# A change to a kernel

A Trainium2 kernel in raw Bass. Each change is traced through the code before it is run; then its result is given, and at the end why.

## The inputs

From the reference program:

~~~python
D_MODEL = 1024
BATCH = 1
SEQ = 2048
DEPTH = 1
DEC_BATCH = 8
DEC_SEQ = 1
PAST_LEN = 4096
PAGE_SIZE = 128
HEAD_DIM = 64
CONV_WIDTH = D_MODEL // 4
CONV_K = 3
FOX_WIDTH = D_MODEL // 2
FOX_HEADS = FOX_WIDTH // HEAD_DIM
MEM_WIDTH = D_MODEL // 4
MEM_HEADS = MEM_WIDTH // HEAD_DIM
MEM_LEN = 256
MIX_WIDTH = CONV_WIDTH + FOX_WIDTH + MEM_WIDTH
D_FF = -(-8 * D_MODEL // (3 * 256)) * 256
Q_BLOCK = 128
EPS = 1e-6
IN_SIZES = (CONV_WIDTH, CONV_WIDTH, CONV_WIDTH, FOX_WIDTH, FOX_WIDTH, FOX_WIDTH, FOX_HEADS, MEM_WIDTH)
IN_WIDTH = sum(IN_SIZES)
kernel_name = "hymba_conv_fox_memory_decode_step"
_drawn_inputs = setup_inputs
def setup_inputs(seed: int = 0) -> dict:
    key = jax.random.key(seed)
    ks = jax.random.split(key, 24)
    n_pages = PAST_LEN // PAGE_SIZE
    n_pool = (DEC_BATCH * n_pages * 5) // 4
    f32 = jnp.float32
    nrm = lambda k, shape, s=1.0: jax.random.normal(k, shape, f32) * s
    page_table = jax.random.permutation(ks[0], n_pool)[:DEC_BATCH * n_pages].reshape(DEC_BATCH, n_pages).astype(jnp.int32)
    return {
        "x_prompt": nrm(ks[1], (BATCH, SEQ, D_MODEL)),
        "x_sample": nrm(ks[2], (DEC_BATCH, DEC_SEQ, D_MODEL)),
        "mem_prompt": nrm(ks[3], (BATCH, MEM_LEN, D_MODEL)),
        "cache_k": nrm(ks[4], (DEPTH, n_pool, PAGE_SIZE, FOX_HEADS, HEAD_DIM)),
        "cache_v": nrm(ks[5], (DEPTH, n_pool, PAGE_SIZE, FOX_HEADS, HEAD_DIM)),
        "cache_logf": jax.nn.log_sigmoid(2.0 + nrm(ks[6], (DEPTH, n_pool, PAGE_SIZE, FOX_HEADS), 1.0)),
        "state_conv": nrm(ks[7], (DEPTH, DEC_BATCH, CONV_K - 1, CONV_WIDTH)),
        "cache_mem_k": nrm(ks[8], (DEPTH, DEC_BATCH, MEM_LEN, MEM_HEADS, HEAD_DIM)),
        "cache_mem_v": nrm(ks[9], (DEPTH, DEC_BATCH, MEM_LEN, MEM_HEADS, HEAD_DIM)),
        "page_table": page_table,
        "norm1_g": 1.0 + nrm(ks[10], (DEPTH, D_MODEL), 0.1),
        "w_in": nrm(ks[11], (DEPTH, D_MODEL, IN_WIDTH), D_MODEL ** -0.5),
        "b_f": 2.0 + nrm(ks[12], (DEPTH, FOX_HEADS), 0.5),
        "conv_w": nrm(ks[13], (DEPTH, CONV_K, CONV_WIDTH), CONV_K ** -0.5),
        "mem_norm_g": 1.0 + nrm(ks[14], (DEPTH, D_MODEL), 0.1),
        "w_mem_kv": nrm(ks[15], (DEPTH, D_MODEL, 2 * MEM_WIDTH), D_MODEL ** -0.5),
        "out_norm_g": 1.0 + nrm(ks[16], (DEPTH, MIX_WIDTH), 0.1),
        "w_out": nrm(ks[17], (DEPTH, MIX_WIDTH, D_MODEL), MIX_WIDTH ** -0.5),
        "norm2_g": 1.0 + nrm(ks[18], (DEPTH, D_MODEL), 0.1),
        "w_gate": nrm(ks[19], (DEPTH, D_MODEL, D_FF), D_MODEL ** -0.5),
        "w_up": nrm(ks[20], (DEPTH, D_MODEL, D_FF), D_MODEL ** -0.5),
        "w_down": nrm(ks[21], (DEPTH, D_FF, D_MODEL), D_FF ** -0.5),
        "final_norm_g": 1.0 + nrm(ks[22], (D_MODEL,), 0.1),
    }
def setup_inputs(seed=0):
    import zlib
    import numpy as np
    out = dict(_drawn_inputs(seed))
    spreads = {}
    factors = {}
    for name, (base, spread) in spreads.items():
        noise = np.random.default_rng([zlib.crc32(name.encode()), seed]).standard_normal(out[name].shape)
        drawn = base * np.exp(spread * noise) if base else spread * noise
        out[name] = __import__('jax').numpy.asarray(drawn.astype(out[name].dtype))
    for name, factor in factors.items():
        out[name] = (out[name] * factor).astype(out[name].dtype)
    return out
~~~

## The kernel

This version passes the check below. Parts that the changes do not touch are left out, as marked.

~~~python
import itertools
from collections import namedtuple
from contextlib import ExitStack, contextmanager
import concourse.bass as bass
from concourse import mybir
F32 = mybir.dt.float32
F32R = mybir.dt.float32r
I32 = mybir.dt.int32
U32 = mybir.dt.uint32
ALU = mybir.AluOpType
ACT = mybir.ActivationFunctionType
AX = mybir.AxisListType
# ... lines 13 to 15 left out
P = 128
D = 1024
SEQ = 2048
HD = 64
CW = 256
FW = 512
MW = 256
FH = FW // HD
MH = MW // HD
MEM = 256
DB = 8
PAGES = 32
D_FF = 2816
DT = D // P
NT = SEQ // P
QCH = 4
FT = D_FF // P
PAIRS = FT // 2
# ... lines 34 to 42 left out
BLK = 512
# ... lines 44 to 67 left out
def alloc(ctx, nc):
# ... lines 69 to 71 left out
    def sb(name, shape, dt=F32):
        return ctx.enter_context(nc.sbuf_tensor(own_name(name), shape, dt))
    def ps(name, shape, dt=F32):
        return ctx.enter_context(nc.psum_tensor(own_name(name), shape, dt))
# ... lines 76 to 115 left out
def project_all(nc, c, io, scratch, dec, shared, common, key_pages, last_page, first_head, y_first):
    W = 428
    NB = 6
    RAWS, SPLIT, XS, OUTS, KEYS = 3, 5, 5, 4, 4
# ... lines 120 to 211 left out
        sb, psum = alloc(ctx, nc)
        h_hi = (c.halves[:].rearrange("p (d t) -> p d t", d=DT // 2), sb("h_hi", [P, DT // 2, 8 * P], F32R))
        h_lo = sb("h_lo", [P, DT, 8 * P], F32R)
        at = RAWS * 2 * W
        raw = common[:, 0:at].rearrange("p (r n) -> p r n", r=RAWS)
        hi, lo = sb("w_hi", [P, SPLIT, 2 * W], F32R), sb("w_lo", [P, SPLIT, 2 * W], F32R)
# ... lines 218 to 229 left out
        head_of, before = sb("head_of", [P, FH]), sb("tile_before", [P, NT, FH])
# ... lines 231 to 245 left out
        ps = psum("ps_proj", [P, 4, BLK])
# ... lines 247 to 251 left out
        kept = shared.o_t.rearrange("p b (e c) -> p (b e) c", e=2)
# ... lines 253 to 852 left out
def attend(nc, c, a, io, scratch, dec, key_of, cache, last_page, y_first, first_root):
    LAG = 3
    BANKS = 3
# ... lines 856 to 863 left out
        for after, item in work:
# ... lines 865 to 920 left out
        part, at = row_cols(head, i)
# ... lines 922 to 946 left out
    with ExitStack() as ctx:
        sb, psum = alloc(ctx, nc)
# ... lines 949 to 954 left out
        with stage(nc, names) as (block, s):
# ... lines 956 to 1154 left out
            def _(pe):
# ... lines 1156 to 1204 left out
                for n in range(SLOTS_ALL):
# ... lines 1206 to 1223 left out
                    if u:
# ... lines 1225 to 1227 left out
                        for r in range(QCH):
                            mm = pe.matmul(out[:, r * HD:(r + 1) * HD], a.o_t[:, k % 2, r * P:(r + 1) * P], c.fold[:], start=True, stop=True)
# ... lines 1230 to 1238 left out
            def _(act):
                def first_square(m):
                    at, width = first_groups[m]
# ... lines 1242 to 1324 left out
            def _(dve):
# ... lines 1326 to 1349 left out
                for n in range(SLOTS_ALL):
# ... lines 1351 to 1383 left out
                    if u:
                        k, parity = chunk_index[u.head, u.ch], u.head % 2
                        part = slice(QCH * u.ch, QCH * u.ch + QCH)
# ... lines 1387 to 1393 left out
def combine(nc, c, io, scratch, dec, first, y_first, first_root, stock, lead):
    N = NT + 1
    SAMP = NT
# ... lines 1397 to 1416 left out
    with ExitStack() as ctx:
        sb, psum = alloc(ctx, nc)
        xn, gain_t = sb("x_normed", [P, D]), c.gain_t
        ss_x, rstd_x = sb("x_sum_squares", [P, N]), sb("x_rstd", [P, N])
        w_hi, w_lo = sb("wo_hi", [P, DT, D], F32R), sb("wo_lo", [P, DT, D], F32R)
# ... lines 1422 to 1433 left out
        at = 0
        rows, at = stock[:, at:at + PW], at + PW
        own, at = stock[:, at:at + 4 * MW].rearrange("p (r i n) -> p r i n", r=2, i=2), at + 4 * MW
        state, at = stock[:, at:at + 3 * CW].rearrange("p (k n) -> p k n", k=3), at + 3 * CW
        weighted, at = stock[:, at:at + 3 * CW].rearrange("p (k n) -> p k n", k=3), at + 3 * CW
        own_head, at = stock[:, at:at + MW], at + MW
        pick = stock[:, at:at + DB * DB].rearrange("p (a b) -> p a b", a=DB)
        at = S1 * PART
        fox_rows, at = stock[:, at:at + FW], at + FW
        new_value, at = stock[:, at:at + FW], at + FW
        last, at = stock[:, at:at + 2 * CW], at + 2 * CW
        last_u, at = stock[:, at:at + CW], at + CW
        u = stock[:, at:at + 3 * CW].rearrange("p (k n) -> p k n", k=3)
        at = PARTS_END
        gate, at = stock[:, at:at + 2 * CW].rearrange("p (k n) -> p k n", k=2), at + 2 * CW
# ... lines 1449 to 1462 left out
        with stage(nc, names) as (block, s):
            w_in = (s.w_in0, s.w_in1, s.w_in2, s.w_in3)
            conv_in, y_in, x_in = (s.conv_in0, s.conv_in1), (s.y_in0, s.y_in1, s.y_in2), (s.x_in0, s.x_in1, s.x_in2)
            stored, h_stored = (s.st0, s.st1, s.st2), (s.h_st0, s.h_st1)
# ... lines 1467 to 1575 left out
            def _(pool):
# ... lines 1577 to 1586 left out
                def ahead_combos(g, half):
                    b11, b12, b21, b22 = weight_blocks(first[:, g])
# ... lines 1589 to 1593 left out
                        pool.tensor_tensor(t["t1"], b12, b11, ALU.subtract).then_inc(s.t_step, 1)
                        pool.tensor_tensor(t["t3"], b22, b12, ALU.subtract)
                    else:
                        pool.wait_ge(s.t_step, 2 * g + 1)
                        pool.tensor_tensor(t["t2"], b22, t["t1"], ALU.subtract).then_inc(s.t_step, 1)
                        pool.wait_ge(s.t_step, 2 * g + 2)
                        pool.tensor_tensor(t["t4"], b21, t["t2"], ALU.subtract)
# ... lines 1601 to 1660 left out
            def _(act):
# ... lines 1662 to 1669 left out
                def square(k):
# ... lines 1671 to 1678 left out
                    for m, (at, width) in enumerate(groups):
                        done = act.activation(junk[:, at:at + width], y[k % 3][:, at:at + width], ACT.Square, accum_out=ss[:, k, m:m + 1])
                    done.then_inc(s.squared, 1)
                def normalise(k):
# ... lines 1683 to 1685 left out
                    for m, (at, width) in enumerate(groups):
                        done = act.activation(yn[k % 2][:, at:at + width], y[k % 3][:, at:at + width], ACT.Copy, scale=rstd[:, k, m:m + 1])
# ... lines 1688 to 1734 left out
            def _(dve):
# ... lines 1736 to 1785 left out
                def sample_conv():
# ... lines 1787 to 1791 left out
                    for back in range(3):
                        done = dve.tensor_tensor(weighted[0:DB, back, :], state[0:DB, 2 - back, :], conv_w[0:DB, back, :], ALU.mult)
# ... lines 1794 to 1855 left out
            def _(pe):
                def turn(k):
# ... lines 1858 to 1878 left out
                def mem_values(r):
# ... lines 1880 to 1883 left out
                    for i in range(2):
                        b = 2 * r + i
                        for t in range(2):
                            mm = pe.matmul(ps_m[0:MH, i, :], dec.mem_scores[:, (2 * b + t) * MH:(2 * b + t + 1) * MH], mem_v[:, b, t, :],
                                           start=(t == 0), stop=(t == 1))
                    mm.then_inc(s.m_made, 1)
                def own_sums(r):
# ... lines 1891 to 1893 left out
                    for i in range(2):
                        b = 2 * r + i
                        mm = pe.matmul(ps_s[0:DB, 0, :], pick[0:MH, b, :], own[0:MH, r % 2, i, :], start=(b == 0), stop=(b == DB - 1))
                    mm.then_inc(s.added, 1)
                def sample_products():
                    pe.wait_ge(s.y_lo, 2 * N)
                    for e in range(2):
                        cols = slice(e * BLK, (e + 1) * BLK)
                        out = ps_y[0:LOW_ROWS + DB, SAMP % 2, cols]
                        for d in range(DT):
# ... lines 1904 to 1910 left out
                            mm = pe.matmul(out, both, w_lo[:, d, cols], start=False, stop=(d == DT - 1))
                        mm.then_inc(s.made, 1)
                turn(0)
                for k in range(N):
# ... lines 1915 to 1919 left out
                    for d in range(DT):
                        if k == 0:
                            pe.wait_ge(s.w_lo, d + 1)
# ... lines 1923 to 1926 left out
                        if d == (4 if k else 6) and k + 1 < N:
                            turn(k + 1)
                        for e in range(2):
                            cols = slice(e * BLK, (e + 1) * BLK)
                            out = ps_y[0:rows_of(k), k % 2, cols]
                            y_hi, y_lo = y_part(k, 0, d, d + 1)[:, 0], y_part(k, 1, d, d + 1)[:, 0]
                            pe.matmul(out, y_hi, w_hi[:, d, cols], start=(d == 0), stop=False)
                            pe.matmul(out, y_hi, w_lo[:, d, cols], start=False, stop=False)
                            mm = pe.matmul(out, y_lo, w_hi[:, d, cols], start=False, stop=(d == DT - 1))
                    mm.then_inc(s.made, 1)
                    if k == 3:
                        pe.wait_ge(s.picked, DB + 1)
                        pe.wait_ge(s.summed, 1)
# ... lines 1940 to 1942 left out
                            own_sums(k - FIRST - 1)
                        if k < FIRST + ROUNDS:
                            mem_values(k - FIRST)
WIDTHS = (344, 344, 340)
PROMPT = (344, 344, 336)
BASES = (0, 344, 688)
STARTS = (0, 688, 1376)
COLUMNS = (0, 688, 1376)
# ... lines 1951 to 1958 stand in the diff
PARTS_END = 6 * PART
A11, A12, S3, A22, S1, S2 = range(6)
LAST_STORES = 16
LEAD = 9 * max(WIDTHS)
def second_combos(lead):
    return lead[:, D:D + 2 * DT * P].rearrange("p (c d n) -> p c d n", c=4, d=DT // 2)
def token_parts(stock):
    return stock[:, 0:PARTS_END].rearrange("p (i d t) -> p i d t", i=6, d=DT // 2)
def first_operands(halves):
    h, n = DT // 2, WIDTHS[0]
    both = halves[:].rearrange("p (s x) -> p s x", s=2)
# ... lines 1970 to 1972 left out
def sample_halves(halves):
    at = DT // 2 * (WIDTHS[0] + P)
    return halves[:, at:at + 2 * DT * DB]
def sample_tail(stock):
    at = PARTS_END + 2 * DT * P
# ... lines 1978 to 1980 left out
def down_halves(halves, j, pair):
    first, at = 8, 8 + 2 * j * P
    return halves[:, first:at].rearrange("p (k j t) -> p k j t", k=2, j=j), halves[:, at:at + 3 * j * pair + P - pair]
def weight_combos(stock):
    return stock[:, PARTS_END:PARTS_END + 2 * DT * P].rearrange("p (c d n) -> p c d n", c=4, d=DT // 2)
def load_tokens(sp, scratch, stock, sc, first_in, others_in):
    n, part = WIDTHS[sc], token_parts(stock)
    src = scratch.h2t.rearrange("(d p) t -> p d t", p=P)
    for dst, d, half in ((A11, 0, 0), (S3, 0, 1), (A22, DT // 2, 1), (A12, DT // 2, 0)):
        at = COLUMNS[sc] + half * n
        sp.dma_start(part[:, dst, :, 0:n], src[:, d:d + DT // 2, at:at + n]).then_inc(first_in if dst == A11 else others_in, 16)
# ... lines 1992 to 1998 left out
PASSES = ("m2", "m5", "m4", "m3", "m1", "m6", "m7")
# ... lines 2000 to 2005 left out
def down_buffers(stock):
    at = PILE * BLK
# ... lines 2008 to 2012 left out
def last_results(stock):
    return stock[:, PARTS_END:PARTS_END + 7 * max(WIDTHS)].rearrange("p (a t) -> p a t", a=7)
def down_rows(w_down):
    return w_down.rearrange("(j a p) n -> p a j n", a=2, p=P)
def gate_up(nc, c, io, scratch, raw, stock, lead):
    SC, ITEMS, M = len(WIDTHS), 2 * PAIRS, len(ORDER)
    N = SC * ITEMS
    W = max(WIDTHS)
    H = DT // 2
    with ExitStack() as ctx:
        sb, psum = alloc(ctx, nc)
# ... lines 2024 to 2046 stand in the diff
                return g % 2 == 1
            def out_of(g):
                return last_out[:, 3:7] if g == N - 1 else act_out
            def sums_of(g):
                return last_out[:, 0:3] if g == N - 1 else sil[:, 0:3]
            def stored_before(q):
                return 16 * sum(len(run_pieces(k // PAIRS)) for k in range(q))
            def all_but_sample(g):
                return PROMPT[g // ITEMS]
# ... lines 2056 to 2062 stand in the diff
                return ap.rearrange("p m d n -> p (m d) n")
            def h_part(m, low, n):
                return h_rest[low][:, m - 1, :, 0:n] if m else h_first[:, low, :, 0:n]
            def operands(b, name):
                if b == 0 and name == "b11":
                    return base_first[:, 0], base_first[:, 1]
                at = SLOT[name] if name in SLOT else BASE[b][name]
                return w_hi[b][:, at], w_lo[b][:, at]
            def s_combo(eng, sc, name):
                n = WIDTHS[sc]
                x = [part[:, i, :, 0:n] for i in range(6)]
                step = 4 * sc - 4
                if name == "s1":
                    eng.wait_ge(s.h_in, 48 * sc)
                    eng.wait_ge(s.a11_in, 16 * sc)
                    eng.tensor_tensor(x[S1], x[S3], x[A22], ALU.add).then_inc(s.s_step, 1)
                elif name == "s2":
                    eng.wait_ge(s.s_step, step + 1)
                    eng.tensor_tensor(x[S2], x[S1], x[A11], ALU.subtract).then_inc(s.s_step, 1)
                elif name == "s3":
                    eng.wait_ge(s.s_step, step + 2)
# ... lines 2084 to 2091 stand in the diff
                    if g >= N:
                        return
                    if g >= 3:
                        sp.wait_ge(s.b_lo, g - 2)
                    sp.wait_ge(s.d_lo, g - 1)
                    sp.dma_start(raw[:, g % 2], gate_up_weights(io, g)).then_inc(w_in[g % 2], 16)
                def tokens(sc):
                    sp.wait_ge(s.h_lo, M * sc - 1)
                    if sc == SC - 1:
                        sp.wait_ge(c.last_h, LAST_STORES)
                        sp.wait_ge(s.tail_out, 32)
                    load_tokens(sp, scratch, stock, sc, s.a11_in, s.h_in)
                def down_ahead():
                    pile, acts, _ = down_buffers(stock)
                    sp.wait_ge(s.h_lo, M * SC - 1)
                    for j in range(PILE):
                        sp.dma_start(pile[:, j, :], down_rows(io.w_down)[:, 0, j, 0:BLK]).then_inc(s.ahead, 16)
                    sp.dma_start(acts[0], scratch.act_c[KEPT.index(PASSES[0]), 0]).then_inc(s.ahead, 16)
                sp.wait_ge(c.last_x, 16)
                sp.dma_start(tail_x[0:DB * DT, :], scratch.x1[SEQ:TOKENS, :].rearrange("t (d n) -> (t d) n", d=DT)).then_inc(s.tail_in, 16)
                sp.wait_ge(s.tail_rooted, 1)
                sp.dma_start(scratch.root, tail_squares[0:DB]).then_inc(s.root_out, 16)
                for g in range(N):
                    if g == 1:
                        sp.wait_ge(s.root_out, 16)
                        sp.dma_start(tail_root, scratch.root.rearrange("t o -> o t").to_broadcast([P, DB])).then_inc(s.root_in, 16)
                    if g == 0 or is_up(g):
                        weights(g + 2)
                    if is_up(g):
                        weights(g + 3)
                    if g == 5:
                        sp.wait_ge(s.tail_step, 2)
                        h2t = scratch.h2t.rearrange("(d p) t -> p d t", p=P)
                        for half in range(2):
                            at = COLUMNS[-1] + half * WIDTHS[-1] + PROMPT[-1]
                            sp.dma_start(h2t[:, :, at:at + SHARE], tail_h[:, :, half * SHARE:(half + 1) * SHARE]).then_inc(s.tail_out, 16)
                    if g % ITEMS == 5 and g // ITEMS + 1 < SC:
                        tokens(g // ITEMS + 1)
                    if g == 2 * ITEMS + 9:
                        sp.wait_ge(s.stored, stored_before(2 * PAIRS))
                        sp.wait_ge(s.sum_stored, stored_before(2 * PAIRS))
                        down_ahead()
                    if is_up(g) and g < N - 1:
                        j = g % ITEMS // 2
                        sp.wait_ge(s.act, g // 2 + 1)
                        for p, at, t, n in run_pieces(g // ITEMS):
                            dst = scratch.act_c[0:3, p, :, j, at:at + n].rearrange("m p t -> p m t")
                            sp.dma_start(dst, sums_of(g)[:, :, t:t + n]).then_inc(s.sum_stored, 16)
# ... lines 2140 to 2148 left out
                sp.wait_ge(s.ahead, 16 * (PILE + 1))
            @block.gpsimd
            def _(pool):
                def combos(g):
                    if g >= N:
                        return
                    b11, b12, b21, b22 = weight_blocks(raw[:, g % 2])
                    t = {name: combo[:, SLOT[name]] for name in ("t1", "t2", "t3", "t4")}
                    pool.wait_ge(w_in[g % 2], 16 * (g // 2))
                    pool.wait_ge(s.t_lo, g)
                    pool.tensor_tensor(t["t1"], b12, b11, ALU.subtract).then_inc(s.t_step, 1)
                    pool.tensor_tensor(t["t3"], b22, b12, ALU.subtract)
                    pool.wait_ge(s.t_step, 2 * g - 3)
                    pool.tensor_tensor(t["t2"], b22, t["t1"], ALU.subtract).then_inc(s.t_step, 1)
                    pool.wait_ge(s.t_step, 2 * g - 2)
                    pool.tensor_tensor(t["t4"], b21, t["t2"], ALU.subtract).then_inc(s.t_made, 1)
                def base_lo(g):
                    if g >= N:
                        return
                    pool.wait_ge(s.b_hi, g + 1)
                    if g == 1:
                        pool.wait_ge(c.last_h, LAST_STORES)
                    b, hi, lo = raw[:, g % 2], w_hi[g % 2], w_lo[g % 2]
                    if g % 2:
                        at = BASE[1]["b11"]
                        pool.tensor_tensor(shape(lo[:, at:at + 2]), b[:, :, 0:P], shape(hi[:, at:at + 2]).bitcast(F32), ALU.subtract).then_inc(s.b_lo, 1)
                        return
                    at = BASE[0]["b21"]
                    pool.tensor_tensor(base_first[:, 1], b[:, 0:H, 0:P], base_first[:, 0].bitcast(F32), ALU.subtract)
                    pool.tensor_tensor(lo[:, at], b[:, H:DT, 0:P], hi[:, at].bitcast(F32), ALU.subtract).then_inc(s.b_lo, 1)
                pool.tensor_scalar(tail_squares[0:DB], tail_squares[0:DB], 1.0 / D, EPS, ALU.mult, ALU.add).then_inc(s.tail_var, 1)
                pool.wait_ge(s.tail_var, 1)
                pool.tensor_tensor(tail_squares[0:DB], tail_squares[0:DB], c.minus_half[0:DB], ALU.pow).then_inc(s.tail_rooted, 1)
                for g in range(N):
                    base_lo(g + 1)
                    combos(g + 2)
                    sc, i = g // ITEMS + 1, g % ITEMS
                    if sc < SC:
                        if i in (8, 12, 16):
                            s_combo(pool, sc, ("s1", "s2", "s3")[(i - 8) // 4])
                        if i == ITEMS - 1:
                            s_combo(pool, sc, "s4")
            @block.scalar
            def _(act):
                def combos_hi(g):
                    if g >= N:
                        return
                    if g >= 2:
# ... lines 2197 to 2203 stand in the diff
                    act.activation(shape(w_hi[g % 2][:, 0:4]), shape(combos_second if g == 1 else combo), ACT.Copy).then_inc(s.t_hi, 1)
                def base_hi(g):
                    if g >= N:
                        return
                    if g >= 2:
                        act.wait_ge(w_in[g % 2], 16 * (g // 2))
                        act.wait_ge(s.done, M * (g - 1))
                    if g == 1:
                        act.wait_ge(c.last_x, 16)
                    hi, b, at, last = w_hi[g % 2], raw[:, g % 2], BASE[g % 2]["b21"], BASE[g % 2]["b22"]
                    if g % 2:
                        act.activation(shape(hi[:, at - 1:at + 1]), b[:, :, 0:P], ACT.Copy)
                    else:
                        if g:
                            act.activation(base_first[:, 0], b[:, 0:H, 0:P], ACT.Copy)
                        act.activation(hi[:, at], b[:, H:DT, 0:P], ACT.Copy)
# ... lines 2220 to 2273 stand in the diff
                        return
                    dve.wait_ge(s.t_hi, g + 1)
                    dve.tensor_tensor(shape(w_lo[g % 2][:, 0:4]), shape(combos_second if g == 1 else combo), shape(w_hi[g % 2][:, 0:4]).bitcast(F32), ALU.subtract).then_inc(s.t_lo, 1)
                def base_lo(g):
                    if g >= N:
                        return
                    last, at = BASE[g % 2]["b22"], BASE[g % 2]["b21"]
                    dve.wait_ge(s.b_hi, g + 1)
                    if g == 0:
                        dve.tensor_tensor(w_lo[0][:, at], raw[:, 0, H:DT, 0:P], w_hi[0][:, at].bitcast(F32), ALU.subtract).then_inc(s.b_first, 1)
                        dve.wait_ge(c.last_x, 16)
                    dve.tensor_tensor(w_lo[g % 2][:, last], raw[:, g % 2, H:DT, P:2 * P], w_hi[g % 2][:, last].bitcast(F32), ALU.subtract).then_inc(s.d_lo, 1)
                def tokens_lo(sc, m):
                    n = WIDTHS[sc]
# ... lines 2288 to 2318 stand in the diff
                    dve.wait_ge(s.root_in, 16)
# ... lines 2320 to 2377 stand in the diff
            @block.tensor
            def _(pe):
                for g in range(N):
                    sc, i, n, b, q = g // ITEMS, g % ITEMS, width(g), g % 2, g // 2
                    if g:
                        pe.wait_ge(s.b_lo, g)
                    if g >= 2:
                        pe.wait_ge(s.t_lo, g + 1)
# ... lines 2386 to 2417 stand in the diff
    N, J = MS * TILES, PAIRS
    ENTRIES = MS * J
    HALF = (slice(0, 6), slice(6, J))
    QUARTER = (slice(0, 3), slice(3, 6), slice(6, 8), slice(8, J))
    SAMP, FOLD = (5, 6), 7
    SAMP_AT = 3
    SAMP_SETS = {"m2": (0, 2), "m4": (0, 1), "m5": (1, 2), "m3": (1, 0)}
    PAIR = 2 * DB
# ... lines 2426 to 2428 left out
    LEFT, RIGHT = slice(0, BLK), slice(BLK, D)
# ... lines 2430 to 2432 left out
    with ExitStack() as ctx:
        sb, psum = alloc(ctx, nc)
        acc = sb("acc", [P, 2, TILES, D])
        w_hi, w_lo = sb("wd_hi", [P, SLOTS_W, BLK], F32R), sb("wd_lo", [P, SLOTS_W, BLK], F32R)
        a_hi, samp = down_halves(c.halves, J, PAIR)
        a_lo = sb("act_lo", [P, 2, J, P], F32R)
# ... lines 2439 to 2444 left out
        at = PARTS_END + 7 * max(WIDTHS)
        rows = stock[:, at:at + BLK]
        ps = psum("ps_down", [P, 8, BLK])
        parts = samp[:, 0:3 * J * PAIR].rearrange("p (s j h t) -> p s j h t", s=3, j=J, h=2)
        names = ("d_in0 d_in1 d_in2 d_in3 d_in4 d_in5 d_in6 d_in7 d_in8 d_in9 stage_in0 stage_in1 stage_in2 combined w_hi w_lo w_used "
                 "a_in0 a_in1 a_hi a_lo gain_in x_in0 x_in1 x_in2 x_in3 x_in4 x_in5 x_in6 x_in7 "
                 "made res squared var rstd normed stored s_in zeroed folded s_sum s_hi s_lo s_made s_row s_fold s_res xs_in s_squared "
                 "s_var s_rstd s_normed s_stored left_squared left_gained left_var left_normed left_stored")
        with stage(nc, names) as (block, s):
# ... lines 2454 to 2606 left out
            def _(act):
# ... lines 2608 to 2638 left out
                for n in range(N):
# ... lines 2640 to 2642 left out
                    if n == 1:
                        act.wait_ge(s.s_sum, 1)
                        act.wait_ge(s.zeroed, 1)
                        for k in range(3):
                            done = act.activation(parts[:, k, :, 0, :], samp_raw[:, :, k], ACT.Copy)
# ... lines 2648 to 2672 left out
            def _(dve):
# ... lines 2674 to 2677 left out
                def piece_lo(n, i):
                    part = pieces(n)[i]
                    dve.wait_ge(s.a_hi, (pieces_through(n - 1) if n else 0) + i + 1)
                    dve.tensor_tensor(a_lo[:, n % 2, part], act_raw[n % 2][:, part], a_hi[:, n % 2, part].bitcast(F32), ALU.subtract).then_inc(s.a_lo, 1)
                def accumulate(n):
# ... lines 2683 to 2688 left out
                    for a, e, op in ADDED[PASSES[m]]:
                        to = acc[:, a, p, e * BLK:(e + 1) * BLK]
                        done = dve.tensor_tensor(to, to, ps[:, n % BANKS, :], op)
# ... lines 2692 to 2704 left out
                for n in range(N):
# ... lines 2706 to 2711 left out
                    if n == 1:
                        dve.wait_ge(s.s_hi, 1)
                        for k in range(3):
                            done = dve.tensor_tensor(parts[:, k, :, 1, :], samp_raw[:, :, k], parts[:, k, :, 0, :].bitcast(F32), ALU.subtract)
# ... lines 2716 to 2737 left out
            def _(pe):
                def sample_products(m, j):
# ... lines 2740 to 2742 left out
                    first, end = PASSES[m] in ("m2", "m5") and j == 0, PASSES[m] in ("m4", "m3") and j == J - 1
# ... lines 2744 to 2747 left out
                    mm = pe.matmul(ps[:, SAMP[e], :], samp[:, at:at + P], w_lo[:, slot, :], start=False, stop=end)
                    if end:
                        mm.then_inc(s.s_made, 1)
                for n in range(N):
# ... lines 2752 to 2754 left out
                    for j in range(J):
                        first, end, slot = j == 0, j == J - 1, (m * J + j) % SLOTS_W
# ... lines 2757 to 2764 left out
                        mm = pe.matmul(out, a_lo[:, n % 2, j, :], w_hi[:, slot, :], start=False, stop=end)
# ... lines 2766 to 2777 left out
def decoder_step(nc, io):
# ... lines 2779 to 2786 left out
    with ExitStack() as whole:
        sb, _ = alloc(whole, nc)
        ident, minus_half = sb("ident", [P, P]), sb("minus_half", [P, 1])
        common, stock = sb("common", [P, 4 * D]), sb("stock", [P, 12 * FW + 5 * D])
        first = common[:].rearrange("p (a d n) -> p a d n", a=2, d=DT)
# ... lines 2792 to 2799 left out
        c = group(halves=halves, gain_t=gain_t, mix_gain=mix_gain, ident=ident, minus_half=minus_half, ident_r=early_sb("ident_r", [P, P], F32R), causal_r=early_sb("causal_r", [P, P], F32R),
# ... lines 2801 to 2806 left out
                  last_h=whole.enter_context(nc.semaphore("last_h")), last_x=whole.enter_context(nc.semaphore("last_x")),
                  chunk_stored=tuple(whole.enter_context(nc.semaphore(f"chunk_stored{k}")) for k in range(NT // QCH)),
                  row_stored=tuple(whole.enter_context(nc.semaphore(f"row_stored{k}")) for k in range(2)),
# ... lines 2810 to 2880 left out
~~~

## The check

Each version is built for the chip and then run in the instruction-level simulator with its race detector on. The run must end, and the outputs must be finite and agree with the reference within bounds. A version can fail by a data race, a semaphore race, a deadlock, NaN or inf, wrong values, a read of memory that it has not written, or a refusal by the build. The simulator fills memory that was never written with NaN and refuses most reads of bytes that still belong to an earlier tile.

## Change 1, to the kernel above

~~~diff
--- before.py
+++ after.py
@@ -1951,8 +1951,10 @@
 SHARE = DB // 2
 PAIRED = SEQ // 2
 HALVES = ("a11", "a12", "a21", "a22")
-ORDER = ("b11", "t2", "t3", "t1", "b21", "t4", "b22")
-SLOT = {"t2": 0, "t3": 1, "t1": 2, "t4": 3}
+ORDER = ("b11", "t1", "t2", "b21", "t3", "b22", "t4")
+BANK = {"b11": 0, "t2": 0, "t3": 0, "t4": 0, "t1": 1, "b21": 2, "b22": 3}
+ADDS = {"t2": "b11", "t3": "t2", "t4": "t3"}
+SLOT = {"t1": 0, "t2": 1, "t3": 2, "t4": 3}
 BASE = ({"b21": 4, "b22": 5}, {"b11": 4, "b21": 5, "b22": 6})
 TOKENS = SEQ + DB
 PART = DT // 2 * max(WIDTHS)
@@ -2024,23 +2026,24 @@
         h_first, base_first = first_operands(c.halves)
         h_rest = sb("h_hi", [P, M - 1, H, W], F32R), sb("h_lo", [P, M - 1, H, W], F32R)
         tail_x, tail_h, tail_root, tail_squares = sample_tail(stock)
-        first = stock[:, 12 * FW + 5 * D - 2 * W:12 * FW + 5 * D].rearrange("p (b t) -> p b t", b=2)
+        at = 12 * FW + 5 * D
+        u2_even, p1 = stock[:, at - 2 * W:at - W], stock[:, at - W:at]
         part, combo = token_parts(stock), weight_combos(stock)
         w0_hi, w0_lo = sb("w0_hi", [P, M - 1, H, P], F32R), sb("w0_lo", [P, M - 1, H, P], F32R)
         w_hi, w_lo = (w0_hi, sb("w1_hi", [P, M, H, P], F32R)), (w0_lo, sb("w1_lo", [P, M, H, P], F32R))
-        u2 = sb("u2", [P, 2, W])
+        u2 = (u2_even, sb("u2_odd", [P, W])[:])
         act_out, sil = [lead[:, 4 * k * W:4 * (k + 1) * W].rearrange("p (a t) -> p a t", a=4) for k in range(2)]
         u3 = lead[:, 8 * W:9 * W]
         combos_second = second_combos(lead)
         last_out = last_results(stock)
         ps = psum("ps_gate_up", [P, 8, BLK])
-        source_of = (A11, S2, S3, S1, A12, A22, S2)
-        names = ("w_in0 w_in1 t_step t_made t_hi t_lo b_hi b_lo d_lo a11_in h_in s_step h_hi h_lo b_first done p1 u2 u3 u4 c22 c11 c21 c12 silu "
-                 "quarter summed act stored sum_stored s_stored ahead t2_hi t2_lo tail_in tail_var tail_rooted root_out root_in tail_turned tail_step tail_out")
+        source_of = (A11, S1, S2, A12, S3, A11, A22)
+        names = ("w_in0 w_in1 t_step t_made t_hi t_lo b_hi b_lo d_lo a11_in h_in s_step h_hi h_lo b_first done p1 u2 u3 u4 c22 c11 c12 silu "
+                 "quarter summed act stored sum_stored s_stored ahead t1_hi t1_lo tail_in tail_var tail_rooted root_out root_in tail_turned tail_step tail_out")
         with stage(nc, names) as (block, s):
             w_in = (s.w_in0, s.w_in1)
             def source(sc, m):
-                return part[:, source_of[m] if sc or m < M - 1 else A11, :, 0:WIDTHS[sc]]
+                return part[:, source_of[m], :, 0:WIDTHS[sc]]
             def width(g):
                 return WIDTHS[g // ITEMS]
             def is_up(g):
@@ -2056,7 +2059,7 @@
             def done(g, name):
                 return M * g + ORDER.index(name) + 1
             def product_bank(g, name):
-                return ps[:, (M * g + ORDER.index(name)) % 8, :]
+                return ps[:, 4 * (g % 2) + BANK[name], :]
             def product(g, name):
                 return product_bank(g, name)[:, 0:width(g)]
             def shape(ap):
@@ -2084,8 +2087,8 @@
                     eng.tensor_tensor(x[S3], x[A11], x[S3], ALU.subtract).then_inc(s.s_step, 1)
                 else:
                     eng.wait_ge(s.s_step, step + 3)
-                    eng.wait_ge(s.h_lo, M * sc + 1)
-                    eng.tensor_tensor(x[S2], x[A12], x[S2], ALU.subtract).then_inc(s.s_step, 1)
+                    eng.wait_ge(s.h_lo, M * sc)
+                    eng.tensor_tensor(x[A11], x[A12], x[S2], ALU.subtract).then_inc(s.s_step, 1)
             @block.sync
             def _(sp):
                 def weights(g):
@@ -2197,7 +2200,7 @@
                         act.wait_ge(s.t_made, g - 1)
                         act.wait_ge(s.done, M * (g - 1))
                     if g == 0:
-                        act.activation(w_hi[0][:, 0], combo[:, 0], ACT.Copy).then_inc(s.t2_hi, 1)
+                        act.activation(w_hi[0][:, 0], combo[:, 0], ACT.Copy).then_inc(s.t1_hi, 1)
                         tokens_hi(0, 1)
                         act.activation(shape(w_hi[0][:, 1:4]), shape(combo[:, 1:4]), ACT.Copy).then_inc(s.t_hi, 1)
                         return
@@ -2220,54 +2223,70 @@
                     act.activation(hi[:, last], b[:, H:DT, P:2 * P], ACT.Copy).then_inc(s.b_hi, 1)
                 def tokens_hi(sc, m):
                     n = WIDTHS[sc]
-                    if sc and m == 6:
-                        act.wait_ge(s.s_step, 4 * sc)
-                    elif sc and m == 0:
+                    name = ORDER[m]
+                    if sc and name == "b11":
                         act.wait_ge(s.a11_in, 16 * sc)
-                    elif sc and m in (4, 5):
+                    elif sc and name in ("b21", "t4"):
                         act.wait_ge(s.h_in, 48 * sc)
                     elif sc:
-                        act.wait_ge(s.s_step, 4 * sc - 4 + {1: 2, 2: 3, 3: 1}[m])
+                        act.wait_ge(s.s_step, 4 * sc - 4 + {"t1": 1, "t2": 2, "t3": 3, "b22": 4}[name])
                     if sc >= 1:
                         act.wait_ge(s.done, M * (ITEMS * sc - 1) + m + 1)
                     act.activation(h_part(m, 0, n), source(sc, m), ACT.Copy).then_inc(s.h_hi, 1)
+                def gated(g, which, ready):
+                    act.wait_ge(ready, g + 1)
+                    act.activation(sil[:, which, 0:width(g)], sil[:, which, 0:width(g)], ACT.Silu).then_inc(s.silu, 1)
                 combos_hi(0)
-                for m in (2, 3):
-                    tokens_hi(0, m)
+                tokens_hi(0, 2)
                 base_hi(0)
-                for m in range(4, M):
+                for m in range(3, M):
                     tokens_hi(0, m)
                 for g in range(N):
                     n, b = width(g), g % 2
+                    turn = g // ITEMS + 1 if g % ITEMS == ITEMS - 1 and g // ITEMS + 1 < SC else 0
                     if g + 1 < N:
                         base_hi(g + 1)
                     act.wait_ge(s.done, done(g, "b11"))
-                    if g >= 2:
-                        act.wait_ge(s.c11, g - 1)
-                    act.activation(first[:, b, 0:n], product(g, "b11"), ACT.Copy).then_inc(s.p1, 1)
+                    if g >= 1:
+                        act.wait_ge(s.c11, g)
+                    act.activation(p1[:, 0:n], product(g, "b11"), ACT.Copy).then_inc(s.p1, 1)
+                    if turn:
+                        tokens_hi(turn, 0)
                     if g + 1 < N:
                         combos_hi(g + 1)
+                    act.wait_ge(s.done, done(g, "t2"))
+                    if g == 0:
+                        act.wait_ge(s.t_lo, 2)
+                    if g == 1:
+                        act.wait_ge(c.last_h, LAST_STORES)
+                    if g >= 2:
+                        act.wait_ge(s.c12, g - 1)
+                    act.activation(u2[b][:, 0:n], product(g, "t2"), ACT.Copy).then_inc(s.u2, 1)
+                    if turn:
+                        for m in (1, 2):
+                            tokens_hi(turn, m)
+                    act.wait_ge(s.done, done(g, "t3"))
+                    if g >= 1:
+                        act.wait_ge(s.c22, g)
+                    act.activation(u3[:, 0:n], product(g, "t3"), ACT.Copy).then_inc(s.u3, 1)
+                    if turn:
+                        for m in range(3, M):
+                            tokens_hi(turn, m)
                     if is_up(g):
-                        if g % ITEMS == ITEMS - 1 and g // ITEMS + 1 < SC:
-                            for m in range(M):
-                                tokens_hi(g // ITEMS + 1, m)
                         continue
-                    act.wait_ge(s.c22, g + 1)
-                    act.activation(sil[:, 3, 0:n], sil[:, 3, 0:n], ACT.Silu).then_inc(s.silu, 1)
-                    act.wait_ge(s.c11, g + 1)
-                    act.activation(sil[:, 0, 0:n], sil[:, 0, 0:n], ACT.Silu).then_inc(s.silu, 1)
-                    act.wait_ge(s.c21, g + 1)
-                    act.activation(sil[:, 1, 0:n], sil[:, 1, 0:n], ACT.Silu).then_inc(s.silu, 1)
-                    act.wait_ge(s.c12, g + 1)
-                    act.activation(sil[:, 2, 0:n], sil[:, 2, 0:n], ACT.Silu).then_inc(s.silu, 1)
+                    gated(g, 0, s.c11)
+                    gated(g, 3, s.c22)
+                    gated(g, 2, s.c12)
+                    act.wait_ge(s.done, done(g, "t4"))
+                    act.activation(sil[:, 1, 0:n], product(g, "t4"), ACT.Silu).then_inc(s.silu, 1)
             @block.vector
             def _(dve):
                 def combos_lo(g):
                     if g >= N:
                         return
                     if g == 0:
-                        dve.wait_ge(s.t2_hi, 1)
-                        dve.tensor_tensor(w_lo[0][:, 0], combo[:, 0], w_hi[0][:, 0].bitcast(F32), ALU.subtract).then_inc(s.t2_lo, 1)
+                        dve.wait_ge(s.t1_hi, 1)
+                        dve.tensor_tensor(w_lo[0][:, 0], combo[:, 0], w_hi[0][:, 0].bitcast(F32), ALU.subtract).then_inc(s.t1_lo, 1)
                         tokens_lo(0, 1)
                         dve.wait_ge(s.t_hi, 1)
                         dve.tensor_tensor(shape(w_lo[0][:, 1:4]), shape(combo[:, 1:4]), shape(w_hi[0][:, 1:4]).bitcast(F32), ALU.subtract).then_inc(s.t_lo, 1)
@@ -2288,31 +2307,36 @@
                     dve.wait_ge(s.h_hi, M * sc + m)
                     dve.tensor_tensor(h_part(m, 1, n), source(sc, m), h_part(m, 0, n).bitcast(F32), ALU.subtract).then_inc(s.h_lo, 1)
                 def quarter(g, name, base, which, read):
-                    n, b, q = width(g), g % 2, g // 2
+                    n, q = width(g), g // 2
                     dst = (out_of(g) if is_up(g) else sil)[:, which, 0:n]
                     dve.wait_ge(s.done, done(g, name))
                     dve.tensor_tensor(dst, base, product(g, name), ALU.add).then_inc(read, 1)
                     if is_up(g):
                         dve.wait_ge(read, g + 1)
-                        dve.wait_ge(s.silu, 4 * q + {3: 1, 0: 2, 1: 3, 2: 4}[which])
+                        dve.wait_ge(s.silu, 4 * q + {0: 1, 3: 2, 2: 3}[which])
                         dve.tensor_tensor(dst, dst, sil[:, which, 0:n], ALU.mult).then_inc(s.quarter, 1)
+                def last_quarter(g):
+                    n, q = width(g), g // 2
+                    dve.wait_ge(s.done, done(g, "t4"))
+                    dve.wait_ge(s.silu, 4 * q + 4)
+                    dve.tensor_tensor(out_of(g)[:, 1, 0:n], product(g, "t4"), sil[:, 1, 0:n], ALU.mult).then_inc(s.quarter, 1)
                 def act_sums(g, which):
                     n, kept, q = width(g), all_but_sample(g), g // 2
                     a11, a21, a12, a22 = [out_of(g)[:, k, 0:n] for k in range(4)]
                     one, two, five = [sums_of(g)[:, k, 0:n] for k in range(3)]
-                    dve.wait_ge(s.quarter, 4 * q + {0: 2, 1: 3, 2: 4}[which])
+                    dve.wait_ge(s.quarter, 4 * q + {0: 2, 2: 3, 1: 4}[which])
                     if which == 0:
                         dve.tensor_tensor(one, a11, a22, ALU.add)
                     elif which == 1:
                         dve.tensor_tensor(two, a21, a22, ALU.add).then_inc(s.summed, 1)
-                        dve.wait_ge(s.summed, 2 * q + 1)
-                        dve.tensor_tensor(a21[:, 0:kept], a21[:, 0:kept], a11[:, 0:kept], ALU.subtract)
+                        dve.wait_ge(s.summed, 2 * q + 2)
+                        dve.tensor_tensor(a21[:, 0:kept], a21[:, 0:kept], a11[:, 0:kept], ALU.subtract).then_inc(s.act, 1)
                     else:
                         dve.tensor_tensor(five, a11, a12, ALU.add).then_inc(s.summed, 1)
-                        dve.wait_ge(s.summed, 2 * q + 2)
-                        dve.tensor_tensor(a12[:, 0:kept], a12[:, 0:kept], a22[:, 0:kept], ALU.subtract).then_inc(s.act, 1)
+                        dve.wait_ge(s.summed, 2 * q + 1)
+                        dve.tensor_tensor(a12[:, 0:kept], a12[:, 0:kept], a22[:, 0:kept], ALU.subtract)
                 def sample_turned():
-                    by_row = product_bank(1, "t3")[:, BLK - DB * DT:].rearrange("p (t d) -> p d t", t=DB)
+                    by_row = product_bank(1, "b21")[:, BLK - DB * DT:].rearrange("p (t d) -> p d t", t=DB)
                     dve.wait_ge(s.tail_turned, 1)
                     dve.tensor_tensor(tail_h, by_row, c.gain_t[:].unsqueeze(2).to_broadcast([P, DT, DB]), ALU.mult).then_inc(s.tail_step, 1)
                 def sample_scaled():
@@ -2320,58 +2344,56 @@
                     dve.wait_ge(s.tail_step, 1)
                     dve.tensor_tensor(tail_h, tail_h, tail_root.unsqueeze(1).to_broadcast([P, DT, DB]), ALU.mult).then_inc(s.tail_step, 1)
                 combos_lo(0)
-                for m in (2, 3):
-                    tokens_lo(0, m)
+                tokens_lo(0, 2)
                 base_lo(0)
-                for m in range(4, M):
+                for m in range(3, M):
                     tokens_lo(0, m)
                 for g in range(N):
                     n, b, q = width(g), g % 2, g // 2
                     turn = g // ITEMS + 1 if g % ITEMS == ITEMS - 1 and g // ITEMS + 1 < SC else 0
-                    dve.wait_ge(s.p1, g + 1)
-                    dve.wait_ge(s.done, done(g, "t2"))
+                    if turn:
+                        tokens_lo(turn, 0)
                     if g == 0:
                         dve.wait_ge(c.last_h, LAST_STORES)
-                    dve.tensor_tensor(u2[:, b, 0:n], product(g, "t2"), first[:, b, 0:n], ALU.add).then_inc(s.u2, 1)
                     if g + 1 < N:
                         combos_lo(g + 1)
                         base_lo(g + 1)
-                    dve.wait_ge(s.done, done(g, "t3"))
+                    dve.wait_ge(s.u2, g + 1)
+                    dve.wait_ge(s.done, done(g, "t1"))
+                    dve.tensor_tensor(u2[b][:, 0:n], u2[b][:, 0:n], product(g, "t1"), ALU.add).then_inc(s.u4, 1)
+                    if turn:
+                        tokens_lo(turn, 1)
                     if g == 1:
                         sample_turned()
-                    dve.wait_ge(s.u2, g + 1)
-                    if g == 0:
-                        dve.wait_ge(s.t_lo, 2)
-                    dve.tensor_tensor(u3[:, 0:n], u2[:, b, 0:n], product(g, "t3"), ALU.add).then_inc(s.u3, 1)
-                    if turn:
-                        tokens_lo(turn, 0)
-                    dve.wait_ge(s.u3, g + 1)
                     if is_up(g):
                         dve.wait_ge(s.stored, stored_before(q))
                         if g // ITEMS == SC - 1:
                             dve.wait_ge(s.s_stored, 16 * (q - (SC - 1) * PAIRS))
+                    else:
+                        dve.wait_ge(s.sum_stored, stored_before(q))
+                    if g == 0:
+                        dve.wait_ge(s.t_lo, 2)
+                    dve.wait_ge(s.p1, g + 1)
+                    quarter(g, "b21", p1[:, 0:n], 0, s.c11)
+                    if turn:
+                        tokens_lo(turn, 2)
+                    dve.wait_ge(s.u3, g + 1)
                     quarter(g, "t1", u3[:, 0:n], 3, s.c22)
-                    dve.tensor_tensor(u2[:, b, 0:n], u2[:, b, 0:n], product(g, "t1"), ALU.add).then_inc(s.u4, 1)
-                    if turn:
-                        tokens_lo(turn, 1)
-                    if not is_up(g):
-                        dve.wait_ge(s.sum_stored, stored_before(q))
-                    quarter(g, "b21", first[:, b, 0:n], 0, s.c11)
                     if is_up(g):
                         act_sums(g, 0)
                     if turn:
-                        tokens_lo(turn, 2)
-                    quarter(g, "t4", u3[:, 0:n], 1, s.c21)
-                    if is_up(g):
-                        act_sums(g, 1)
-                    if turn:
                         tokens_lo(turn, 3)
                     dve.wait_ge(s.u4, g + 1)
-                    quarter(g, "b22", u2[:, b, 0:n], 2, s.c12)
+                    quarter(g, "b22", u2[b][:, 0:n], 2, s.c12)
                     if is_up(g):
                         act_sums(g, 2)
                     if turn:
-                        for m in range(4, M):
+                        tokens_lo(turn, 4)
+                    if is_up(g):
+                        last_quarter(g)
+                        act_sums(g, 1)
+                    if turn:
+                        for m in range(5, M):
                             tokens_lo(turn, m)
                     if g == 2:
                         sample_scaled()
@@ -2386,32 +2408,34 @@
                         pe.wait_ge(s.d_lo, g + 1)
                     for m, name in enumerate(ORDER):
                         if g == 0 and m in (1, 2):
-                            pe.wait_ge(s.t2_lo if m == 1 else s.t_lo, 1)
+                            pe.wait_ge(s.t1_lo if m == 1 else s.t_lo, 1)
                         if g == 0 and name == "b21":
                             pe.wait_ge(s.b_first, 1)
                         if g == 0 and name == "b22":
                             pe.wait_ge(s.d_lo, 1)
-                        if g == 1 and name == "t2":
+                        if g == 1 and name == "t1":
                             pe.wait_ge(s.t_lo, 2)
                         if g == 1 and name == "b22":
                             pe.wait_ge(s.d_lo, 2)
                         if i == 0 and (sc or m):
                             pe.wait_ge(s.h_lo, M * sc + m)
-                        if g == 1 and name == "t3":
+                        if g == 1 and name == "b21":
                             pe.wait_ge(s.tail_in, 16)
                             pe.transpose(product_bank(g, name)[:, BLK - DB * DT:], tail_x[0:DB * DT, :], c.ident[0:DB * DT, 0:DB * DT]).then_inc(s.tail_turned, 1)
-                        if m == 0 and g >= 2:
-                            pe.wait_ge(s.c12, g - 1)
-                        if m >= 1:
-                            pe.wait_ge((s.p1, s.u2, s.u3, s.u4, s.c11, s.c21)[m - 1], g)
+                        if name in ADDS:
+                            pe.wait_ge({"t2": s.p1, "t3": s.u2, "t4": s.u3}[name], g + 1)
+                        elif g >= 2 and name == "b11":
+                            pe.wait_ge(*((s.quarter, 2 * g - 4 + 2) if is_up(g) else (s.silu, 2 * g)))
+                        elif g >= 2:
+                            pe.wait_ge({"t1": s.c22, "b21": s.c11, "b22": s.c12}[name], g - 1)
                         acc = product(g, name)
                         all_hi, all_lo = operands(b, name)
                         h_hi, h_lo = h_part(m, 0, n), h_part(m, 1, n)
                         for d in range(H):
                             a_hi, a_lo = all_hi[:, d, :], all_lo[:, d, :]
-                            pe.matmul(acc, a_hi, h_hi[:, d, :], start=d == 0, stop=False)
-                            pe.matmul(acc, a_hi, h_lo[:, d, :], start=False, stop=False)
-                            mm = pe.matmul(acc, a_lo, h_hi[:, d, :], start=False, stop=d == H - 1)
+                            pe.matmul(acc, a_hi, h_hi[:, d, :], start=d == 0 and name not in ADDS, stop=False, skip_group_check=name in ADDS)
+                            pe.matmul(acc, a_hi, h_lo[:, d, :], start=False, stop=False, skip_group_check=name in ADDS)
+                            mm = pe.matmul(acc, a_lo, h_hi[:, d, :], start=False, stop=d == H - 1, skip_group_check=name in ADDS)
                         mm.then_inc(s.done, 1)
 def down(nc, c, io, scratch, common, stock):
     MS, TILES, SLOTS_W, STAGES, BANKS = len(PASSES), PAIRED // P, 14, 3, 5
~~~

### Trace

1. Hunks in order.
- Constants: new `ORDER`, `BANK`, `ADDS`, `SLOT` (t1 takes slot 0).
- Buffers: `first` becomes `u2_even` and a single `p1` at the end of `stock`; `u2_odd` is new; `source_of` is reordered; `c21` goes; `t2_hi`/`t2_lo` become `t1_hi`/`t1_lo`; `source` loses its special case.
- `product_bank`: bank `4 * (g % 2) + BANK[name]`.
- `s_combo` s4: writes `A11`, waits `h_lo >= M * sc`.
- `combos_hi`: rename.
- ScalarE loop: copies p1, u2, u3 out of PSUM; Silu of t4 reads PSUM; `tokens_hi` calls spread out.
- `combos_lo`: rename.
- `quarter`, `last_quarter`, `act_sums`: new counts; `sample_turned` reads the `b21` bank.
- VectorE loop reordered; `sample_turned()` moves.
- TensorE loop: new waits, transpose moved to `b21`, `ADDS` products without `start`.

2. Constants: M = 7, PAIRS = 11, ITEMS = 22, N = 66, W = 344. Even g uses banks 0 to 3, odd g banks 4 to 7. `done(1, name)`: b11 8, t1 9, t2 10, b21 11, t3 12, b22 13, t4 14.

3. Arithmetic. Pairs are b11·A11, t1·S1, t2·S2, b21·A12, t3·S3, b22·S4, t4·A22, as before. S4 now sits in slot `A11`, where the old `source` already found it for sc = 0. Bank 0 holds p1, then u2, u3, and u3 + t4, the old c21. Only `b11` carries `start`, over the same columns `0:width(g)`, so later matmuls find the bits set and add; the Trainium skill's page "PSUM — Partial Sum Buffer" states this and allows a synchronised read in mid-group. How the builder treats `skip_group_check` is not printed. The lines of `ahead_combos` that place slots for g = 0, 1 are left out.

4. Can TensorE add into bank 0 while ScalarE reads it? `pe.wait_ge({"t2": s.p1, "t3": s.u2, "t4": s.u3}[name], g + 1)` puts each addition after the copy, and each copy waits on its `done`. At g = 0 the values are 1, at g = 65 they are 66. Ordered both ways.

5. Reuse two trips later. Odd g: `2 * g - 4 + 2` is 4 at g = 3; `last_quarter(1)` is the fourth `quarter` increment. At g = 65 it is 128 = 4·31 + 4, from `last_quarter(63)`. Even g: `silu >= 2 * g` is 4 at g = 2, the Silu of t4 at g = 0; 128 at g = 64. The counts agree. Banks 1, 2, 3 wait `c22`, `c11`, `c12 >= g - 1`, the last VectorE reader of each at g − 2; the `u4` read of bank 1 is issued before the `c22` read on the same strict FIFO queue.

6. SBUF buffers. `p1`: `act.wait_ge(s.c11, g)` covers the read at g − 1. `u3`: `s.c22 >= g`. `u2[b]`: `s.c12 >= g - 1`; VectorE waits `u2` before its add and `u4` before `b22`. `u3` (lead 2752:3096) overlaps `combos_second` (1024:3072); `act.wait_ge(s.t_lo, 2)` precedes it at g = 0. `last_out[:, 6]` spans 10320:10664 and `u2_even` starts at 10576: its last read raises `c12` to 65, `gated(64, 2, s.c12)` waits for that, ScalarE then raises `p1` to 66, and VectorE waits `p1 >= 66` before writing. Closed. What `combine` keeps under `p1` and `u2_odd` is left out.

7. `sil[:, 1]` is now written by ScalarE. The store of the previous sums reads it; VectorE waits `s.sum_stored` before raising `c11`, and `gated(g, 0, s.c11)` precedes the write. Silu order 0, 3, 2, 1 matches `{0: 1, 3: 2, 2: 3}` and `4 * q + 4`. Quarter order 0, 3, 2, 1 matches `{0: 2, 2: 3, 1: 4}`. `summed` rises first at `five`, then at `two`, giving `2q + 1` and `2q + 2` as written. ScalarE may read PSUM, and each VectorE add has one PSUM input.

8. Turn at g = 21. `h_hi` and `h_lo` rise for m = 0..6 in order, to 7..13. s4 overwrites `A11` after `h_lo >= 7`, the `tokens_lo(1, 0)` read, and after `s_step >= 3`. `tokens_hi(1, 5)` waits `s_step >= 4`. s4 follows `combos(23)`, which needs `t_lo >= 23`, given early in VectorE's trip 21. `tokens_hi(1, 6)` needs t4 done, which needs `u3 >= 22`, issued before it. No cycle arises here or at g = 43. At g = 0, `t_lo >= 2` needs `t_hi >= 2`, issued before ScalarE's wait.

9. The sample transpose. At g = 1, `name == "b21"`, TensorE writes bank 4 + 2 = 6, columns 448:512, and raises `tail_turned`. The next branches: `b21` is not in `ADDS`, and both `elif` need `g >= 2`. So the twelve `b21` matmuls into bank 6, columns 0:344, all 128 partitions, follow with no wait.

10. Is the VectorE read of bank 6 kept apart from those matmuls? `sample_turned` waits only `s.tail_turned >= 1`. The removed code had `dve.wait_ge(s.done, done(g, "t3"))` directly before `sample_turned()`, on the product that shared the bank. The waits now before it at g = 1: `t_hi >= 3` (ScalarE had seen `done >= 8`), `b_hi >= 3` (earlier still), `u2 >= 2` (`done >= 10`), and `done(1, "t1")` = 9. None reaches 11. The wait for 11 comes later, inside `quarter(g, "b21", ...)`. In the other direction TensorE waits on no `tail_step`.

11. The columns are disjoint, but the Trainium skill's PSUM page states that two engines on one bank and quadrant collide even at different addresses, and that guarding goes by bank. The overlap is also likely in time: VectorE is released by `u2 >= 2` about when t2 ends, and `tail_turned` fires just as the `b21` matmuls begin. A VectorE read and TensorE writes on bank 6 are unordered.

12. Weighing. The arithmetic, the semaphore counts and the turn close on printed lines, and no deadlock shows. The SBUF growth is negative, since `u2` of two rows becomes one row. The one open fault is the bank 6 conflict at g = 1; the lack of ordering holds on every schedule and is met on the second trip of `gate_up`, before any output comparison. A pass would need the detector to judge PSUM by bytes rather than by bank. The expected first failure is a data race, a PSUM bank conflict between `sample_turned` and the `b21` matmuls.

Verdict before the run: it fails with a data race (chance of passing: 22 in 100).

### Result

The version failed with a data race.

~~~text
PsumBankConflict: PSUM bank conflict (core 0): DVE READ(ps_gate_up_102) and the earlier PE WRITE(ps_gate_up_102) both use PSUM bank 6, partitions 0-31, and nothing orders them: the earlier instruction is PE instruction #7117 and engine DVE is only synchronized with PE instructions through #7105.
Prior Instruction I-28789 :  PE Matmult out=[dt.float32@ps_gate_up_102_set+3072:[[4096, 128], [1, 344]]] in=[dt.float32r@h_hi_95_set+3784:[[8256, 128], [1, 344]], dt.float32r@w1_lo_100_set+2944:[[3584, 128], [1, 128]]] start_tensor_calc=False stop_tensor_calc=True tile_size=(128, 128) tile_position=(0, 0)  update:S[done]++1
Current Instruction I-26775 : DVE TensorTensor wait:S[tail_turned]>=1 out=[dt.float32@stock_4_set+10432:[[11264, 128], [1, 64]]] in=[dt.float32@ps_gate_up_102_set+3520:[[4096, 128], [1, 8], [8, 8]], dt.float32@gain_turned_6_set:[[8, 128], [1, 8], [0, 8]]] op=AluOpType.mult  update:S[tail_step]++1
~~~

## Trying a fix

Step 10 found it. PE #7117 is the last `b21` matmul at g = 1, base 3072 in bank 6; the DVE read at 3520 is `sample_turned`, synchronized only through #7105, the transpose behind `tail_turned`. The read must wait for `done(1, "b21")`, 11, before `c11` frees the bank.

~~~diff
--- before.py
+++ after.py
@@ -2365,4 +2365,5 @@
                         tokens_lo(turn, 1)
                     if g == 1:
+                        dve.wait_ge(s.done, done(g, "b21"))
                         sample_turned()
                     if is_up(g):
~~~

With `done >= 11` every `b21` matmul ends before the read, and columns 448:512 keep the transpose. The next TensorE write to bank 6, at g = 3, needs `c11 >= 2`, raised after the read. At g = 1 TensorE reaches 11 through `b_lo`, `t_lo`, `p1` and `tail_in`, none of which needs this wait, so no deadlock shows. The risk is a hidden fault later: a reused PSUM or SBUF buffer, or what `combine` and `down` keep in `stock`. The printed counts close, which makes a pass likely. Chance of passing: 84 in 100.

The patched version passed the check.

The run confirms that one wait in front of `sample_turned()` clears the conflict and leaves no second fault that the simulator reports; the patched version was not run on a chip. The patch cures the fault and keeps the whole change. It gives up only the overlap of that read with the `b21` matmuls at g = 1, and `quarter(g, "b21", ...)` waits for the same count shortly afterwards.

## Why change 1 failed

The rule that decides the case comes from the Trainium skill's page "PSUM — Partial Sum Buffer": two engines in one bank and quadrant collide even on disjoint columns. Before the change, `dve.wait_ge(s.done, done(g, "t3"))` stood directly before the read, on the product that shared its bank. A chip would be harmed whenever the two overlap (not run): that page reports a collision error and mostly wrong data for the reader.

The trace in hindsight. The forecast before the run was right. Step 10 decided it by listing the waits before `sample_turned` and naming the removed one; steps 9 and 11 gave the bank and the bank rule. Step 12's doubt about bytes or banks is settled: the message objects by bank and partitions. Steps 3 and 6 left open the handling of `skip_group_check`, the slots placed by `ahead_combos`, and what `combine` keeps under `p1` and `u2_odd`; the patched version adds one wait only, so these hold in the simulator. Step 11's timing overlap was an estimate, and the message needs only the missing order. The trace named no second fault, and the run shows none.

To carry over. When a change remaps PSUM banks or moves a PSUM read within an engine's loop, list every access that another engine makes to that bank in the same quadrants, disjoint columns included. Check that each of them is ordered either before the read or after it; a wait for the instruction that produced the read's own bytes does not order those issued after that instruction.
